# A change to a kernel

A Trainium2 kernel in raw Bass. Each change is traced through the code before it is run; then its result is given, and at the end why.

## The inputs

From the reference program:

~~~python
D_MODEL = 1024
BATCH = 1
SEQ = 1024
DEPTH = 1
GRID_W = 64
CTX_LEN = 256
H_A = 8
KV_A = 2
G_A = H_A // KV_A
DH_A = 64
WINDOW = 128
BLOCK = 128
BAND = BLOCK + 2 * WINDOW
H_B = 8
NOPE_B = 64
ROPE_B = 32
V_B = 64
Q_RANK = 384
KV_RANK = 256
MLA_SCALE = (NOPE_B + ROPE_B) ** -0.5
W_QA = H_A * DH_A
W_KA = KV_A * DH_A
W_VA = KV_A * DH_A
IN_WIDTHS = (W_QA, W_KA, W_VA, Q_RANK, KV_RANK, ROPE_B)
IN_DIM = sum(IN_WIDTHS)
SPLIT_POINTS = tuple(int(v) for v in np.cumsum(IN_WIDTHS)[:-1])
MIX_DIM = H_A * DH_A + H_B * V_B
N_EXPERTS = 16
CAP_FACTOR = 2
D_FF = 512
ROPE_BASE = 10000.0
EPS = 1e-6
CHUNK = 64
GDN_HEADS = 4
GDN_DK = 128
GDN_DV = 128
GDN_CONV = 4
ATT_HEADS = 8
ATT_DH = 64
ATT_BAND = 9
REL_CLIP = 128
D_FF_2 = 2816
FFN_CONV = 3
KEY_A = GDN_HEADS * GDN_DK
VAL_A = GDN_HEADS * GDN_DV
WIDTH_B = ATT_HEADS * ATT_DH
IN_SIZES = (KEY_A, KEY_A, VAL_A, VAL_A, GDN_HEADS, GDN_HEADS,
            WIDTH_B, WIDTH_B, WIDTH_B, D_MODEL, D_MODEL)
D_IN = sum(IN_SIZES)
def setup_inputs(seed=0):
    out = dict(first_inputs(seed))
    for name, value in second_inputs(seed + 1).items():
        if name != "x":
            out[name + "_2"] = value
    return out
def setup_inputs(seed=0):
    import zlib
    import numpy as np
    out = dict(_drawn_inputs(seed))
    spreads = {}
    factors = {'ctx': 2.696,
     'b_mod': 6.66,
     'norm_attn': 8.0,
     'norm_ffn': 6.896,
     'sink': 8.0,
     'q_norm': 8.0,
     'kv_norm': 8.0,
     'w_q_up': 2.856,
     'norm_mix_w_2': 4.714,
     'gdn_norm_w_2': 7.558,
     'norm_ffn_w_2': 13.36,
     'conv_ffn_b_2': 14.256,
     'norm_final_w_2': 7.48,
     'rel_bias_2': 3.419}
    for name, (base, spread) in spreads.items():
        noise = np.random.default_rng([zlib.crc32(name.encode()), seed]).standard_normal(out[name].shape)
        drawn = base * np.exp(spread * noise) if base else spread * noise
        out[name] = __import__('jax').numpy.asarray(drawn.astype(out[name].dtype))
    for name, factor in factors.items():
        out[name] = (out[name] * factor).astype(out[name].dtype)
    return out
~~~

## The kernel

This version passes the check below. Parts that the changes do not touch are left out, as marked.

~~~python
import numpy as np
import concourse.bass as bass
from concourse import mybir
F32 = mybir.dt.float32
BF16 = mybir.dt.bfloat16
U32 = mybir.dt.uint32
I32 = mybir.dt.int32
ALU = mybir.AluOpType
ACT = mybir.ActivationFunctionType
AX = mybir.AxisListType
P = 128
D = 1024
KD = D // P
SEQ, CTX = 1024, 256
NT, NC = SEQ // P, CTX // P
# ... lines 16 to 18 left out
NEG = -1e30
# ... lines 20 to 26 left out
NE, CAP, FF = 16, 128, 512
KF = FF // P
GH, GDK = 4, 128
CHUNK = 64
HS, DS = 8, 64
# ... lines 32 to 37 stand in the diff
    def put(self, ins):
        ins.then_inc(self.sem, 1)
        self.n += 1
    def wait(self):
        self.eng.wait_ge(self.sem, self.n)
    def __call__(self, ins):
        self.put(ins)
        self.wait()
class Core:
# ... lines 47 to 52 left out
    def sem(self, name):
        self.mine.append(self.nc.alloc_semaphore(name))
        return self.mine[-1]
    def kept_sem(self, name):
        return self.nc.alloc_semaphore(name)
# ... lines 58 to 61 left out
    def area(self, name, at, *shape, dtype=F32, parts=P):
        n = int(np.prod(shape)) * (2 if dtype == BF16 else 4) // 4
        assert at + n <= self.words, (name, at, n, self.words)
        return self.nc.alloc_sbuf_tensor_at(name, [parts, *shape], dtype, offset=self.base + 4 * at)
    def bank(self, b, n=BANK):
        return self.ps[:, BANK * b:BANK * b + n]
def transpose_groups(c, name, groups, ident):
    nc = c.nc
    tp, by_act, by_dve = (c.sem(f"{name}_{x}") for x in ("transposed", "out_act", "out_dve"))
    with nc.Block(no_gpsimd_drain=True) as block:
# ... lines 72 to 82 left out
        def _(act):
            for i in range(0, len(groups), 2):
                pieces, target, scale, shift = groups[i]
                act.wait_ge(tp, i + 1)
                src = c.ps[0:target.shape[0], BANK * (i % 8):BANK * (i % 8) + P * len(pieces)]
                nc.scalar.activation(target, src, ACT.Identity, scale=1.0 if scale is None else scale,
                                     bias=0.0 if shift is None else shift).then_inc(by_act, 1)
        @block.vector
        def _(dve):
            for i in range(1, len(groups), 2):
                pieces, target, scale, shift = groups[i]
                dve.wait_ge(tp, i + 1)
                src = c.ps[0:target.shape[0], BANK * (i % 8):BANK * (i % 8) + P * len(pieces)]
                if shift is not None:
                    ins = nc.vector.tensor_scalar(target, src, scale, shift, ALU.mult, ALU.add)
                elif scale is not None:
                    ins = nc.vector.tensor_scalar(target, src, scale, None, ALU.mult)
# ... lines 100 to 106 left out
def first_rows(c, k, d, x, later_x, ring, part):
# ... lines 108 to 110 left out
    squared, rooted, inverted, normed, turned, by_act, by_dve = (
        c.sem(f"rows_{s}") for s in ("squared", "rooted", "inverted", "normed", "turned", "by_act", "by_dve"))
    with nc.Block(no_gpsimd_drain=True) as block:
        @block.sync
        def _(sp):
# ... lines 116 to 123 left out
            for t in range(4):
                sp.dma_start(x[:, t, :], d["x"][0, P * t:P * t + P, :]).then_inc(k.tile_in[t], 16)
            sp.dma_start(k.w_in[0][:, :, :], d["w_in0"]).then_inc(k.w_in_in[0], 16)
            sp.wait_ge(sums, 3)
            for t in range(4, NT):
                sp.dma_start(later_x[:, t - 4, :], d["x"][0, P * t:P * t + P, :]).then_inc(k.tile_in[t], 16)
# ... lines 130 to 132 left out
        def _(act):
# ... lines 134 to 136 left out
            for t in range(4):
                act.wait_ge(k.tile_in[t], 16)
                if t:
                    act.wait_ge(squared, t)
                nc.scalar.activation(k.junk[:, :], x[:, t, :], ACT.Square, scale=D ** -0.5, accum_out=k.stat[:, 0, t:t + 1]).then_inc(squared, 1)
                act.wait_ge(squared, t + 1)
                nc.scalar.activation(k.stat[:, 1, t:t + 1], k.stat[:, 0, t:t + 1], ACT.Sqrt, bias=k.eps[:, 0:1]).then_inc(rooted, 1)
            act.wait_ge(scales, 1)
            for q in range(0, KD, 2):
                act.wait_ge(turned, q + 1)
                nc.scalar.activation(k.hT[:, q, 0:BANK], c.bank(q), ACT.Identity, scale=k.scale_a[:, q:q + 1],
# ... lines 148 to 168 left out
        def _(dve):
# ... lines 170 to 175 left out
            for t in range(4):
                dve.wait_ge(rooted, t + 1)
                nc.vector.reciprocal(k.stat[:, 2, t:t + 1], k.stat[:, 1, t:t + 1]).then_inc(inverted, 1)
                dve.wait_ge(inverted, t + 1)
                nc.vector.tensor_scalar(x[:, t, :], x[:, t, :], k.stat[:, 2, t:t + 1], None, ALU.mult).then_inc(normed, 1)
# ... lines 181 to 191 left out
def project_in(c, k, d, x, junk, slab, parts, ones):
# ... lines 193 to 195 left out
    mm, vec, copied, sq, scaled, sd, rs, link, turn = (c.sem(f"in_{s}") for s in
                                                       ("product", "rotated", "copied", "squares", "scaled", "root", "recip", "banks", "link"))
    squared, rooted, inverted, normed, turned, by_act, by_dve = (
        c.sem(f"late_rows_{s}") for s in ("squared", "rooted", "inverted", "normed", "turned", "by_act", "by_dve"))
# ... lines 200 to 213 left out
    with nc.Block(no_gpsimd_drain=True) as block:
        @block.sync
        def _(sp):
            for dst, src in k.late_constants:
                sp.dma_start(dst, src).then_inc(k.late_in, 16)
            for t in range(NT, NK):
                sp.dma_start(x[:, t - 4, :], d["ctx"][0, P * (t - NT):P * (t - NT) + P, :]).then_inc(k.tile_in[t], 16)
# ... lines 221 to 228 left out
        def _(pe):
            def turn(slot):
                for i in (2 * slot, 2 * slot + 1):
                    t0, n, q = groups[i]
                    pe.wait_ge(normed, t0 + n - 4)
                    if i >= 2:
                        pe.wait_ge((by_act, by_dve)[i % 2], i // 2)
                    for j in range(n):
                        last = nc.tensor.transpose(bank_of(i)[:, P * j:P * j + P], x[:, t0 - 4 + j, P * q:P * q + P], k.ident[:, :])
                    last.then_inc(turned, 1)
# ... lines 239 to 277 left out
        def _(dve):
# ... lines 279 to 316 left out
            def normed_rows(first, end):
                for t in range(first, end):
                    dve.wait_ge(rooted, t - 3)
                    nc.vector.reciprocal(k.stat[:, 2, t:t + 1], k.stat[:, 1, t:t + 1]).then_inc(inverted, 1)
                    dve.wait_ge(inverted, t - 3)
                    nc.vector.tensor_scalar(x[:, t - 4, :], x[:, t - 4, :], k.stat[:, 2, t:t + 1], None, ALU.mult).then_inc(normed, 1)
            def turned_out(slot):
                i = 2 * slot + 1
                dve.wait_ge(turned, i + 1)
                scale, shift = factors(i)
                nc.vector.tensor_scalar(target(i), bank_of(i), scale, shift, ALU.mult, ALU.add).then_inc(by_dve, 1)
# ... lines 328 to 356 left out
        def _(act):
            def squares(first, end):
                for t in range(first, end):
                    act.wait_ge(k.tile_in[t], 16)
                    if t > 4:
                        act.wait_ge(squared, t - 4)
                    nc.scalar.activation(junk[:, :], x[:, t - 4, :], ACT.Square, scale=D ** -0.5, accum_out=k.stat[:, 0, t:t + 1]).then_inc(squared, 1)
                    act.wait_ge(squared, t - 3)
                    nc.scalar.activation(k.stat[:, 1, t:t + 1], k.stat[:, 0, t:t + 1], ACT.Sqrt, bias=k.eps[:, 0:1]).then_inc(rooted, 1)
            def turned_out(slot):
                i = 2 * slot
                act.wait_ge(turned, i + 1)
                scale, shift = factors(i)
                nc.scalar.activation(target(i), bank_of(i), ACT.Identity, scale=scale, bias=shift).then_inc(by_act, 1)
            squares(4, NT)
            n_sq = 0
            for t in range(NK):
# ... lines 374 to 380 left out
                if t >= 2:
                    act.wait_ge(vec, 3 * (t - 1))
                    act.wait_ge(scaled, t - 1)
# ... lines 384 to 389 left out
                for a, n, s in parts:
                    if n_sq:
                        act.wait_ge(sq, n_sq)
                    nc.scalar.activation(junk[:, 0:n], raw[:, a:a + n], ACT.Square,
                                         scale=n ** -0.5, accum_out=k.lstat[:, 0, t, s:s + 1]).then_inc(sq, 1)
# ... lines 395 to 402 left out
                last.then_inc(scaled, 1)
# ... lines 404 to 470 left out
def attend_pairs(c, k, name, pairs, bufs, bias_in=None, before=None):
# ... lines 472 to 487 left out
    def second(u):
        return 2 * BANK if pairs[u].tiles <= 4 else 2 * BANK - P
    def scores(u, e, a, m):
        at = SET * BANK * (u % 2) + e * second(u) + a
        return c.ps[:, at:at + m]
    def both(u):
        at = SET * BANK * (u % 2)
# ... lines 495 to 508 left out
        at = BANK * (TURN + use_of_piece[g] % 2)
# ... lines 510 to 513 left out
    with nc.Block(no_gpsimd_drain=True) as block:
# ... lines 515 to 517 left out
        def _(pe):
            def turn(s, part):
                for g in of_pair[s][part]:
                    _, a, m, _, _ = pieces[g]
                    pe.wait_ge(evened, 2 * s + 1 + (a + m - 1) // pairs[s].tiles)
                    if use_of_piece[g] >= 2:
                        pe.wait_ge(*freed[use_of_piece[g] - 2])
                    for j in range(m):
                        last = nc.tensor.transpose(turn_bank(g, P * m)[:, P * j:P * j + P], tile_of(s, a + j), k.ident[:, :])
                    last.then_inc(turned, 1)
# ... lines 528 to 579 left out
        def _(dve):
# ... lines 581 to 588 left out
            for s in range(-2, n + 1):
                u = s + 2
                if u < n:
# ... lines 592 to 599 left out
                    else:
# ... lines 601 to 605 left out
                        for e in range(2):
                            step.put(nc.vector.tensor_tensor_reduce(out=pre[:, u % 2, e, 0:m], in0=scores(u, e, 0, m), in1=pair.bias[e],
                                                                    scale=1.0, scalar=NEG, op0=ALU.add, op1=ALU.max,
                                                                    accum_out=st[:, 0, e:e + 1]))
# ... lines 610 to 630 left out
        def _(act):
            for s in range(-2, n):
# ... lines 633 to 635 left out
                if u < n:
# ... lines 637 to 643 left out
                    for e in range(2):
                        nc.scalar.activation(prob[:, u % 3, e, 0:m], scores(u, e, 0, m) if pre is None else pre[:, u % 2, e, 0:m],
                                             ACT.Exp, bias=st[:, 1, e:e + 1], accum_out=st[:, 2, e:e + 1]).then_inc(exped, 1)
def attend_latent(c, k, name, heads, bufs, d):
# ... lines 648 to 656 left out
        at = W * (u % 2)
# ... lines 658 to 664 left out
        at = BANK * (TURN + (3 * u + i) % 2)
        return c.ps[:, at:at + P * PART[i][1]]
    def turned_out(eng, u, i):
        if i == 1:
            eng.wait_ge(out_dve, u + 1)
        else:
            eng.wait_ge(out_act, 2 * u + (1 if i == 0 else 2))
# ... lines 672 to 674 left out
    with nc.Block(no_gpsimd_drain=True) as block:
# ... lines 676 to 690 left out
        def _(pe):
            def turn(u, i):
                g = 3 * u + i
                if g >= 2:
                    turned_out(pe, (g - 2) // 3, (g - 2) % 3)
                a, m = PART[i]
                for j in range(m):
                    last = nc.tensor.transpose(turn_bank(u, i)[:, P * j:P * j + P], prob[:, u % 3, P * (a + j):P * (a + j) + P],
                                               k.ident[:, :])
                last.then_inc(turned, 1)
# ... lines 701 to 763 left out
        def _(act):
            for s in range(-2, n):
# ... lines 766 to 771 left out
                if u < n:
# ... lines 773 to 776 left out
                    nc.scalar.activation(prob[:, u % 3, :], scores(u), ACT.Exp, bias=st[:, 0, u % 2:u % 2 + 1],
                                         accum_out=st[:, 1, u % 2:u % 2 + 1]).then_inc(exped, 1)
# ... lines 779 to 781 left out
def first_attention(c, k, d, upto=99):
# ... lines 783 to 789 left out
    k.junk = k.tmp
    k.w_in_in = [c.sem(f"w_in_in{i}") for i in range(3)]
    k.w_out_in = [c.kept_sem(f"w_out_in{i}") for i in range(2)]
    k.late_in = c.sem("late_constants_in")
    k.tile_in = [c.kept_sem(f"tile_in{t}") for t in range(NK)]
# ... lines 795 to 873 left out
    k.w_out_gated = c.kept_sem("w_out_gated")
    attend_latent(c, k, "latent", heads, bufs, d)
def mix_and_route(c, k, d):
    nc = c.nc
    product, first_out, combined, w_summed, rows_summed, squared, rooted, inverted, normed, turned, h_by_act, h_by_dve, logits = (
        c.sem(f"mix_{s}") for s in ("product", "first_out", "combined", "w_summed", "rows_summed", "squared", "rooted", "inverted", "normed",
# ... lines 880 to 883 left out
    x1, xn, h2T, junk, stat = k.x1, k.xn, k.h2T, k.junk, k.stat
# ... lines 885 to 910 left out
    with nc.Block(no_gpsimd_drain=True) as block:
        @block.sync
        def _(sp):
            for t in range(NT):
                sp.dma_start(x1[:, t, :], d["x"][0, P * t:P * t + P, :]).then_inc(k.tile_in[t], 16)
# ... lines 916 to 961 left out
        def _(pe):
# ... lines 963 to 978 left out
            def turn(t):
                pe.wait_ge(normed, t + 1)
                if t:
                    pe.wait_ge(h_by_act, t)
                    pe.wait_ge(h_by_dve, t)
                for q in range(KD):
                    last = nc.tensor.transpose(c.ps[:, 4 * BANK + P * q:4 * BANK + P * q + P], xn[:, t % 4, P * q:P * q + P], k.ident[:, :])
                last.then_inc(turned, 1)
# ... lines 987 to 1048 left out
        def _(act):
            def turned_out(t):
                act.wait_ge(turned, t + 1)
                if t >= 2:
                    act.wait_ge(rated, t - 1)
                for q in range(4):
                    last = nc.scalar.activation(h2T[:, t % 2, q, :], c.ps[:, 4 * BANK + P * q:4 * BANK + P * q + P], ACT.Identity,
                                                scale=k.scale_f[:, q:q + 1], bias=k.mod[:, 16 + q, 0:1])
                last.then_inc(h_by_act, 1)
# ... lines 1058 to 1066 left out
            def roots(t):
                act.wait_ge(combined, complete(t))
                if t:
                    act.wait_ge(squared, t)
                nc.scalar.activation(junk[:, :], x1[:, t, :], ACT.Square, scale=D ** -0.5, accum_out=stat[:, 0, t:t + 1]).then_inc(squared, 1)
                act.wait_ge(squared, t + 1)
                nc.scalar.activation(stat[:, 1, t:t + 1], stat[:, 0, t:t + 1], ACT.Sqrt, bias=k.eps[:, 0:1]).then_inc(rooted, 1)
            for p in range(NPAIR):
# ... lines 1075 to 1078 left out
                if p:
                    turned_out(2 * p - 2)
                    turned_out(2 * p - 1)
                    routed_out(2 * p - 2)
                roots(2 * p)
                if p:
                    routed_out(2 * p - 1)
                roots(2 * p + 1)
            turned_out(NT - 2)
            exponents(0)
            turned_out(NT - 1)
# ... lines 1090 to 1099 left out
        def _(dve):
# ... lines 1101 to 1104 left out
            def turned_out(t):
                dve.wait_ge(turned, t + 1)
                if t >= 2:
                    dve.wait_ge(rated, t - 1)
                for q in range(4, 8):
                    last = nc.vector.tensor_scalar(h2T[:, t % 2, q, :], c.ps[:, 4 * BANK + P * q:4 * BANK + P * q + P], k.scale_f[:, q:q + 1],
                                                   k.mod[:, 16 + q, 0:1], ALU.mult, ALU.add)
                last.then_inc(h_by_dve, 1)
            def normed_tile(t):
                dve.wait_ge(rooted, t + 1)
                nc.vector.reciprocal(stat[:, 2, t:t + 1], stat[:, 1, t:t + 1]).then_inc(inverted, 1)
# ... lines 1116 to 1119 left out
                nc.vector.tensor_scalar(xn[:, t % 4, :], x1[:, t, :], stat[:, 2, t:t + 1], None, ALU.mult).then_inc(normed, 1)
# ... lines 1121 to 1143 left out
            low, high = slice(0, BANK), slice(BANK, D)
            for p in range(NPAIR):
                a, b, part = x1[:, 2 * p, :], x1[:, 2 * p + 1, :], k.mix_part[:, p % 2, :]
                if p:
                    turned_out(2 * p - 2)
                dve.wait_ge(k.tile_in[2 * p], 16 * 2)
                dve.wait_ge(product, made(p, 2))
                nc.vector.tensor_tensor(a[:, low], a[:, low], c.bank(0), ALU.add).then_inc(combined, 1)
                if p:
                    turned_out(2 * p - 1)
# ... lines 1154 to 1166 left out
                dve.wait_ge(k.tile_in[2 * p + 1], 16 * 2)
# ... lines 1168 to 1172 left out
                if p == NPAIR - 1:
                    turned_out(NT - 2)
                normed_tile(2 * p + 1)
            turned_out(NT - 1)
# ... lines 1177 to 1180 left out
            for r in range(NR):
                top, left = vals[:, 8 * r:8 * r + 8], affT[:, :] if r else c.bank(6)[0:32 + NE, :]
                step(nc.vector.max(top, left))
                step.put(nc.vector.max_index(idxs[:, 8 * r:8 * r + 8], top, left))
# ... lines 1185 to 1187 left out
            step.put(nc.vector.tensor_copy(rev[0][32:32 + NE, :], vals[32:32 + NE, ::-1]))
            step.put(nc.vector.tensor_copy(rev[1][32:32 + NE, :], idxs[32:32 + NE, ::-1]))
# ... lines 1190 to 1192 left out
            for b in range(2):
                step.put(nc.vector.tensor_copy(sel[:, b:4:2, :], c.bank(b)[:, 0:2 * NE].rearrange("p (i e) -> p i e", e=NE)))
            step.wait()
            step.put(nc.vector.tensor_tensor(k.valT[:, :], sel[:, 0, :], sel[:, 1, :], ALU.max))
            step.put(nc.vector.tensor_tensor(sel[:, 4, :], sel[:, 0, :], sel[:, 1, :], ALU.is_ge))
# ... lines 1198 to 1201 left out
def experts(c, k, d):
# ... lines 1203 to 1208 left out
    with nc.Block(no_gpsimd_drain=True) as block:
        @block.sync
        def _(sp):
# ... lines 1212 to 1217 left out
            for e in range(3, NE):
                sp.wait_ge(s["hidden"], e - 2)
                sp.dma_start(wg[e % 3][:, :, :], d["w_gate"][e]).then_inc(k.wg_in[e % 3], 16)
                sp.dma_start(wu[e % 3][:, :, :], d["w_up"][e]).then_inc(k.wg_in[e % 3], 16)
                sp.wait_ge(s["down"], e - 2)
# ... lines 1223 to 1228 stand in the diff
        def _(pool):
            def gather(e):
                nc.gpsimd.indirect_dma_start(out=x[:, e % 4, :], out_offset=None, in_=k.xn_dram,
                                             in_offset=bass.IndirectOffsetOnAxis(ap=k.idxT[:, e:e + 1], axis=0)
                                             ).then_inc(gathered[e % 4], 16)
# ... lines 1234 to 1290 left out
        def _(act):
            def turned(e):
# ... lines 1293 to 1295 left out
                for q in range(4, 8):
                    last = nc.scalar.activation(xT[:, e % 2, q, :], c.ps[:, P * q:P * q + P], ACT.Identity,
                                                scale=k.scale_f[:, q:q + 1], bias=k.mod[:, 16 + q, 0:1])
# ... lines 1299 to 1338 left out
                    result(e - 1)
            result(NE - 1)
def join_blocks(c, k, d, loads, x, xw, junk, stat, hT, w_z, w_ba, ring, ring_in, ba_rows, z, w_v, T, T3):
    nc = c.nc
    squared, weighed, weighed_sq, rooted, inverted, scaled, passed, rooted2, inverted2, normed, turned, by_act, by_dve = (
# ... lines 1344 to 1350 stand in the diff
    with nc.Block(no_gpsimd_drain=True) as block:
        @block.sync
# ... lines 1353 to 1359 stand in the diff
            for i in range(2):
                sp.dma_start(ring[i][:, :, :], d["w_feat"][i]).then_inc(ring_in[i], 16)
            for t in range(NT):
                sp.wait_ge(scaled, t + 1)
                sp.dma_start(k.x_dram[P * t:P * t + P, :], x[:, t, :]).then_inc(x_out[t], 16)
# ... lines 1365 to 1369 left out
            for t in range(NT):
                sp.wait_ge(x_out[t], 16)
# ... lines 1372 to 1375 left out
        def _(act):
            def roots(t):
                act.wait_ge(squared, t + 1)
                if t == 0:
                    act.wait_ge(warmed, 1)
                nc.scalar.activation(stat[:, 1, t:t + 1], stat[:, 0, t:t + 1], ACT.Sqrt, bias=k.eps[:, 0:1]).then_inc(rooted, 1)
            def roots2(t):
                act.wait_ge(passed, t + 1)
                nc.scalar.activation(stat[:, 5, t:t + 1], stat[:, 4, t:t + 1], ACT.Sqrt, bias=k.eps[:, 0:1]).then_inc(rooted2, 1)
            def turned_out(t):
                act.wait_ge(turned, t + 1)
                for q in range(4):
# ... lines 1388 to 1410 stand in the diff
                if t == 5:
                    act.wait_ge(ba_made, 1)
                    nc.scalar.activation(ba_rows[:, :, :], c.ps[:, 4 * BANK:6 * BANK].rearrange("p (b n) -> p b n", b=2), ACT.Identity).then_inc(ba_out, 1)
                if t == 6:
                    act.wait_ge(ba_picked, 1)
                    nc.scalar.activation(k.ba[:, :, :], c.bank(6)[:, 0:8 * NT].rearrange("p (t n) -> p t n", t=NT), ACT.Identity)
        @block.vector
        def _(dve):
            def first(t):
                dve.wait_ge(k.tile_in[t], 16 * 3)
                nc.vector.tensor_tensor(xw[:, t, :], x[:, t, :], k.norm_rows[:, :], ALU.mult).then_inc(weighed, 1)
            def second(t):
# ... lines 1423 to 1433 stand in the diff
                dve.wait_ge(inverted2, t + 1)
                dve.wait_ge(scaled, t + 1)
                nc.vector.tensor_scalar(xw[:, t, :], x[:, t, :], stat[:, 6, t:t + 1], None, ALU.mult).then_inc(normed, 1)
# ... lines 1437 to 1458 stand in the diff
            for t in range(NT):
                dve.wait_ge(x_out[t], 16)
            nc.vector.tensor_tensor(T[:, 0, :, :], B12, B11, ALU.subtract).then_inc(rows_summed, 1)
            dve.wait_ge(rows_summed, 1)
            nc.vector.tensor_tensor(T[:, 1, :, :], B22, T[:, 0, :, :], ALU.subtract).then_inc(rows_summed, 1)
# ... lines 1464 to 1471 left out
        def _(pe):
            def turn(t):
                pe.wait_ge(normed, t + 1)
                if t >= 2:
                    pe.wait_ge(by_act, t - 1)
                    pe.wait_ge(by_dve, t - 1)
                for q in range(KD):
                    last = nc.tensor.transpose(turned_at(t, q), xw[:, t, P * q:P * q + P], k.ident[:, :])
                last.then_inc(turned, 1)
            def gate(t):
                if t == 0:
                    pe.wait_ge(k.w_z_in, 16)
                pe.wait_ge(by_act, t + 1)
                pe.wait_ge(by_dve, t + 1)
                if t >= 4:
                    pe.wait_ge(copied, t - 3)
                for q in range(KD):
# ... lines 1489 to 1500 stand in the diff
                    pe.wait_ge(k.second_in, 16 * (len(loads) + 1))
                    for half in range(2):
                        for q in range(KD):
                            g = 32 * (q % 4)
                            last = nc.tensor.matmul(c.bank(4 + half)[g:g + 32, :], w_ba[:, q, :], hT[:, q, BANK * half:BANK * half + BANK],
# ... lines 1506 to 1513 left out
def first_experts(c, k, d):
    nc, F = c.nc, k.F
    k.x1 = c.area("x1", F + 9216, NT, D)
    k.xn = c.area("xn", F + 17408, 4, D)
    k.h2T = c.area("h2T", F + 21504, 2, KD, P)
    at = F + 23552
# ... lines 1520 to 1524 left out
    k.junk = c.area("route_junk", k.rope_at, D)
    k.gate_slab, k.gate_part = [c.area(f"gate_slab{i}", F + a, KD, BANK) for i, a in enumerate((1024, 5120))], [c.area("gate_part0", k.silu_rows_at + 392, BANK),
                                                                                                         c.area("gate_part1", k.rope_at + D, BANK)]
# ... lines 1528 to 1531 left out
    k.xn_dram = nc.dram_tensor("xn_rows", (SEQ, D), F32).ap()
    k.y_dram = nc.dram_tensor("expert_sums", (SEQ, D), F32).ap()
    k.norm_rows_in = c.kept_sem("norm_rows_in")
    k.wg_in, k.wd_in = [c.sem(f"wg_in{i}") for i in range(3)], [c.sem(f"wd_in{i}") for i in range(3)]
    k.expert_w = ([c.area(f"expert_wg{i}", F + a, KD, FF) for i, a in enumerate((25600, 38832, 5120))],
                  [c.area(f"expert_wu{i}", F + a, KD, FF) for i, a in enumerate((29696, 42928, 9216))],
                  [c.area(f"expert_wd{i}", F + a, KF, D) for i, a in enumerate((33792, 1024, 13312))])
    k.gathered = [c.sem(f"moe_gathered{i}") for i in range(4)]
    mix_and_route(c, k, d)
    gate = k.gate_a_at
    k.moe = (k.xn, c.area("expert_xT", F + 21504, 2, KD, P), c.area("expert_silu", gate, FF),
             c.area("expert_h", gate + 512, FF), c.area("expert_hT", k.silu_rows_at, KF, P),
             [c.area("expert_y0", F + 23552, D), c.area("expert_y1", F + 24576, D)])
# ... lines 1545 to 1550 stand in the diff
    x["pick16"] = (np.arange(P)[:, None] % 32 == np.arange(NE)[None, :]).astype(np.float32)
    for n in ("w_gate", "w_up", "w_down"):
        w = a[n][0]
        x[n] = np.ascontiguousarray(w.reshape(NE, w.shape[1] // P, P, w.shape[2]).transpose(0, 2, 1, 3))
    x["norm_final"] = rows(a["norm_final"])
class Filler:
# ... lines 1557 to 1564 left out
        at = max(self.points.values(), default=0)
# ... lines 1566 to 1583 left out
    def copy_out(self, act, key):
        nc = self.c.nc
        while 8 * (self.out + 1) <= self.points[key]:
# ... lines 1587 to 1595 left out
            nc.scalar.activation(to, self.c.bank(6 + half), ACT.Identity, scale=self.k.qb_scale[:, f:f + 1]).then_inc(self.copied, 1)
# ... lines 1597 to 1604 left out
def delta_features(c, k, d, hT, w, w_in, qv, kT, v_tile, acc, u, sq, T, T3, S, part, rows, w_v):
    nc = c.nc
    rows_out, picked = c.sem("feat_rows_out"), c.sem("feat_picked")
    made, w_summed, first_out, corner_out, combined, tapped, conv, ready, squared, summed = (
        c.sem(f"feat_{s}") for s in ("product", "w_summed", "first_out", "corner_out", "combined", "tapped", "convolved", "ready", "squared",
# ... lines 1610 to 1624 left out
        flat, at = qv[:, :, :, :, :].rearrange("p h t r n -> p (h t r n)"), 2 * P * (NT * h + t0) - CHUNK
# ... lines 1626 to 1639 left out
        at = (2 * f + g) * K + K - 1 - j
        return k.conv_taps[:, at:at + 1]
    with nc.Block(no_gpsimd_drain=True) as block:
# ... lines 1643 to 1648 left out
        def _(pool):
# ... lines 1650 to 1661 left out
            for f in range(N):
                if f < 4:
                    for g in range(2 * f, 2 * f + 2):
# ... lines 1665 to 1667 left out
                        nc.gpsimd.tensor_tensor(by_tile(sq[:, g % 2, :]), feature(g), feature(g), ALU.mult).then_inc(squared, 1)
                if f + 2 < N:
                    weight_sums(f + 2)
            pool.wait_ge(squared, 8)
        @block.tensor
        def _(pe):
            for f in range(N):
                pe.wait_ge(w_in[f % 2], 16 * (f // 2 + 1))
                for m in ORDER:
# ... lines 1677 to 1691 left out
                    if m == 5 and 1 <= f < 5:
                        pe.wait_ge(squared, 2 * f)
# ... lines 1694 to 1715 left out
        def _(act):
            for f in range(N):
# ... lines 1718 to 1731 left out
                for g in range(2):
# ... lines 1733 to 1735 left out
                    nc.scalar.activation(acc[:, g, :], u[:, g, :], ACT.Identity, scale=tap(f, g, 0)).then_inc(tapped, 1)
# ... lines 1737 to 1771 left out
def delta_tokens(c, k, d, hT, w_v, v, qv, kT, v_tile, kd, kbg, vb, rows, fill):
    nc = c.nc
    rows_link = c.sem("first_rows_link")
    linear, exped, logged, gated, sums, exponents, scaled = (c.sem(f"gates_{s}") for s in ("linear", "exp", "log", "gate", "sums", "exponents",
# ... lines 1776 to 1784 left out
    with nc.Block(no_gpsimd_drain=True) as block:
# ... lines 1786 to 1794 left out
        def _(pe):
            def turn(t):
                if t >= 2:
                    pe.wait_ge(used, 3 * (t - 1))
                for h in range(GH):
                    nc.tensor.transpose(c.bank(2 + 2 * (t % 2))[:, P * h:P * h + P], kT[:, h, P * t:P * t + P], k.ident[:, :])
                for h in range(GH):
                    i = 2 * P * (NT * h + t) - CHUNK
                    x = flat[:, i:i + P] if i > 0 else v_tile[:, :]
                    last = nc.tensor.transpose(c.bank(3 + 2 * (t % 2))[:, P * h:P * h + P], x, k.ident[:, :])
                last.then_inc(turned, 1)
# ... lines 1806 to 1827 left out
        def _(act):
# ... lines 1829 to 1836 left out
            for s, (r, scale, eps) in enumerate(((G_DQ, float(GDK), k.eps_q), (G_DK, 1.0, k.eps))):
                for i in range(2):
                    squares = c.bank(6)[:, 16 * (2 * s + i):16 * (2 * s + i) + 16].rearrange("p (j g b) -> p g b j", j=4, g=2)
# ... lines 1840 to 1847 left out
            nc.scalar.activation(k.chunk_decay[:, :, :], k.chunk_decay[:, :, :], ACT.Exp).then_inc(scaled, 1)
# ... lines 1849 to 1851 left out
        def _(dve):
# ... lines 1853 to 1876 left out
            dve.wait_ge(scaled, 1)
# ... lines 1878 to 1891 left out
def delta_inverse(c, k, qv, kT, kbg, vb, PT, w, fill, gates_turned):
    nc = c.nc
    spread, made, exps, exps_q, paired, at, placed, masked, one, base, t1, t1_out, z, sub, fin, uv_out, wt_out, link = (
        c.sem(f"inv_{s}") for s in ("spread", "made", "decay", "decay_q", "paired", "rows", "placed", "masked", "first", "base", "t1", "t1_out",
# ... lines 1896 to 2126 left out
def gated_norm(c, k, o, z, tmp, cols, oaT, loads, fill):
# ... lines 2128 to 2131 left out
    with nc.Block(no_gpsimd_drain=True) as block:
# ... lines 2133 to 2167 left out
        def _(act):
            act.wait_ge(sums, 1)
            nc.scalar.activation(cols[:, 1, :], cols[:, 0, :], ACT.Sqrt, scale=1.0 / GDK, bias=k.eps[:, 0:1]).then_inc(rooted, 1)
# ... lines 2171 to 2178 left out
def mix_branches(c, k, d, hT, aT, bT, big, small, S, T, Ta, Tb, part, pr, sig, w_o, x, slot, xn, norm_row, stat, junk, hT3, ffn_w, ffn_S, WT, copies):
# ... lines 2180 to 2182 left out
    made, rows_summed, w_summed, first_out, corner_out, combined, opened, scaled, mixed = (
        c.sem(f"branch_{s}") for s in ("product", "rows_summed", "w_summed", "first_out", "corner_out", "combined", "opened", "scaled", "mixed"))
    w_o_in, row_in = [c.sem(f"w_out_2_in{i}") for i in range(2)], c.sem("norm_row_in")
    w_o_summed, t_summed, made_o, copied_o, added = (c.sem(f"out_{s}") for s in ("w_summed", "t_summed", "product", "copied", "added"))
    squared, rooted, inverted, normed, turned, by_act, by_dve = (
        c.sem(f"x3_{s}") for s in ("squared", "rooted", "inverted", "normed", "turned", "by_act", "by_dve"))
# ... lines 2189 to 2246 left out
    with nc.Block(no_gpsimd_drain=True) as block:
        @block.sync
        def _(sp):
            def small_in(g):
                sp.dma_start(small[g % 2][:, :, :], d["w_branch"][g - G]).then_inc(s_in[g % 2], 16)
            def row(t):
                sp.dma_start(x[:, slot[t], :], k.x_dram[P * t:P * t + P, :]).then_inc(k.tile_in[t], 16)
# ... lines 2254 to 2284 left out
        def _(pool):
# ... lines 2286 to 2309 left out
            for i, n in ((0, 0), (1, 1), (2, 3)):
                pool.wait_ge(squared, n + 1)
# ... lines 2312 to 2323 left out
        def _(pe):
            def turn(n):
                pe.wait_ge(normed, n + 1)
                if n:
                    pe.wait_ge(by_act, n)
                    pe.wait_ge(by_dve, n)
                for q in range(KD):
                    last = nc.tensor.transpose(c.ps[:, 4 * BANK + P * q:4 * BANK + P * q + P], xn[:, n % 4, P * q:P * q + P], k.ident[:, :])
                last.then_inc(turned, 1)
# ... lines 2333 to 2398 left out
        def _(act):
            def turned_out(n):
                t = TILES[n]
                act.wait_ge(turned, n + 1)
                nc.scalar.activation(hT3[:, 0:4, P * t:P * t + P], c.bank(4).rearrange("p (q n) -> p q n", q=4), ACT.Identity).then_inc(by_act, 1)
            for g in range(N):
# ... lines 2405 to 2409 left out
                if g > G:
                    act.wait_ge(scaled, 2 * (g - G))
# ... lines 2412 to 2424 left out
            for n in range(NT + 1):
                if n < NT:
                    t = TILES[n]
                    act.wait_ge(added, tile_done(n))
                    if n:
                        act.wait_ge(squared, n)
                    nc.scalar.activation(junk[:, :], x[:, slot[t], :], ACT.Square, scale=D ** -0.5, accum_out=stat[:, 0, t:t + 1]).then_inc(squared, 1)
                    act.wait_ge(squared, n + 1)
                    nc.scalar.activation(stat[:, 1, t:t + 1], stat[:, 0, t:t + 1], ACT.Sqrt, bias=k.eps[:, 0:1]).then_inc(rooted, 1)
# ... lines 2434 to 2438 left out
        def _(dve):
# ... lines 2440 to 2449 left out
            def scale(g, f):
# ... lines 2451 to 2455 left out
                nc.vector.tensor_tensor(sig[:, at, :], sig[:, at, :], pr[:, f, :], ALU.mult).then_inc(scaled, 1)
            def add(g, f):
                at = 2 * (g - 12) + f
                dve.wait_ge(scaled, 2 * (g - G) + f + 1)
                nc.vector.tensor_tensor(sig[:, at, :], sig[:, at, :], sig[:, 8 + at, :], ALU.add).then_inc(mixed, 1)
            def normed_tile(n):
                t = TILES[n]
                dve.wait_ge(rooted, n + 1)
                nc.vector.reciprocal(stat[:, 2, t:t + 1], stat[:, 1, t:t + 1]).then_inc(inverted, 1)
# ... lines 2465 to 2471 left out
            def turned_out(n):
                t = TILES[n]
                dve.wait_ge(turned, n + 1)
                nc.vector.tensor_copy(hT3[:, 4:8, P * t:P * t + P], c.bank(5).rearrange("p (q n) -> p q n", q=4)).then_inc(by_dve, 1)
# ... lines 2476 to 2483 left out
            def out_sums(i, first):
                at, part = USED * i, copies[:, i % 2, :]
                near, far = ([x[:, slot[PAIRS * a + i], H * b:H * b + H] for b in range(2)] for a in range(2))
                if first:
# ... lines 2488 to 2492 left out
                    dve.wait_ge(k.tile_in[i], 16 * 4)
# ... lines 2494 to 2505 left out
                    dve.wait_ge(k.tile_in[PAIRS + i], 16 * 4)
# ... lines 2507 to 2900 left out
def ffn_down(c, k, d, act_rows, last_rows, w, sums, x, stat, junk, out):
# ... lines 2902 to 2904 left out
    used, a_summed, b_summed, made, added, squared, meaned, rooted, inverted, scaled, stored = (
        c.sem(f"down_{s}") for s in ("used", "a_summed", "b_summed", "product", "added", "squared", "mean", "root", "inverse", "scaled",
# ... lines 2907 to 2934 left out
    with nc.Block(no_gpsimd_drain=True) as block:
        @block.sync
        def _(sp):
            for f in range(2 * N - 2, 2 * N):
                sp.dma_start(k.act_dram[f], last_rows[f % 2]).then_inc(rows_out, 16)
            for s in range(RING, STEPS):
# ... lines 2941 to 2943 left out
                if s == RING + 3:
# ... lines 2945 to 2947 left out
                    for t in range(NT):
                        sp.dma_start(x[:, t, :], k.x_dram[P * t:P * t + P, :]).then_inc(k.tile_in[t], 16)
                    sp.dma_start(k.norm_rows2[:, :], d["norm_final_2"]).then_inc(k.norm_rows_in, 16)
            for t in range(NT - 1):
                sp.wait_ge(scaled, t + 1)
                sp.dma_start(out[0, P * t:P * t + P, :], x[:, t, :]).then_inc(stored, 16)
            for half in range(2):
                sp.wait_ge(scaled, NT + half)
# ... lines 2956 to 3007 left out
        def _(dve):
# ... lines 3009 to 3013 left out
            def add(p, t):
                if p == 0:
                    for a in (0, 1):
                        dve.wait_ge(k.tile_in[4 * a + t], 16 * k.turn_down)
# ... lines 3018 to 3023 left out
            def mean(t):
                dve.wait_ge(squared, {0: 2 * t + 2, 1: 8 + 4 + t % 4 + 1}[t // 4])
                nc.vector.tensor_tensor(stat[:, 2, t:t + 1], stat[:, 0, t:t + 1], stat[:, 1, t:t + 1], ALU.add).then_inc(meaned, 1)
            def scale(t):
                dve.wait_ge(rooted, t + 1)
                nc.vector.reciprocal(stat[:, 4, t:t + 1], stat[:, 3, t:t + 1]).then_inc(inverted, 1)
                dve.wait_ge(inverted, t + 1)
                for a, b in ((0, D),) if t < NT - 1 else ((0, H), (H, D)):
                    nc.vector.scalar_tensor_tensor(x[:, t, a:b], x[:, t, a:b], stat[:, 4, t:t + 1], k.norm_rows2[:, a:b], ALU.mult,
                                                   ALU.mult).then_inc(scaled, 1)
            for s in range(STEPS):
# ... lines 3035 to 3041 left out
                if p == 5 and 4 <= j < 8:
                    mean(j - 4)
                    scale(j - 4)
            for t in range(4):
                add(6, t)
                mean(t + 4)
                scale(t + 4)
        @block.scalar
        def _(act):
            def square(t, b):
                nc.scalar.activation(junk[:, :], x[:, t, H * b:H * b + H], ACT.Square, scale=D ** -0.5,
                                     accum_out=stat[:, b, t:t + 1]).then_inc(squared, 1)
            def root(t):
                act.wait_ge(meaned, t + 1)
                nc.scalar.activation(stat[:, 3, t:t + 1], stat[:, 2, t:t + 1], ACT.Sqrt, bias=k.eps[:, 0:1]).then_inc(rooted, 1)
            for t in range(4):
                act.wait_ge(added, added_upto(4, t))
                for b in range(2):
                    if t or b:
                        act.wait_ge(squared, 2 * t + b)
                    square(t, b)
                root(t)
            for t in range(4, 8):
                act.wait_ge(added, added_upto(5, t - 4))
                act.wait_ge(squared, 8 + t - 4)
                square(t, 0)
            for t in range(4, 8):
                act.wait_ge(added, added_upto(6, t - 4))
                act.wait_ge(squared, 12 + t - 4)
                square(t, 1)
                root(t)
def second_block(c, k, d, out):
    nc = c.nc
    at = [k.F2]
    def put(name, *shape, dtype=F32):
        n = int(np.prod(shape)) * (2 if dtype == BF16 else 4) // 4
        t = c.area("s_" + name, at[0], *shape, dtype=dtype)
        at[0] += -(-n // 8) * 8
        return t
    loads = []
    def loaded(name, *shape, dtype=F32):
        t = put(name, *shape, dtype=dtype)
        loads.append((t[:], d[name]))
        return t
    k.tri, k.same, k.first_half, k.second_half = (loaded(n, P) for n in ("tri", "same", "first_half", "second_half"))
# ... lines 3087 to 3093 stand in the diff
    k.gates, k.chunk_decay = put("gates", 16, NT * GH), put("chunk_decay", 2, NT * GH)
    k.ba, k.cols = put("ba", NT, 2 * GH), put("cols", 2, NT * GH)
    k.second_in, k.n_second = c.sem("second_in"), len(loads)
    A = at[0]
    assert A <= k.F
    k.x_dram = nc.dram_tensor("x_rows", (SEQ, D), F32).ap()
# ... lines 3100 to 3106 left out
    top = c.words - NT * D
    assert M == k.F + 5680
# ... lines 3109 to 3113 left out
    join_blocks(c, k, d, loads, k.x2, c.area("x2_weighed", top - NT * D, NT, D),
                c.area("junk2", M + 16384, 2, D), c.area("join_stat", M + 18432, 7, NT), hT, k.w_z, w_ba, ring, ring_in,
# ... lines 3116 to 3142 left out
    h_in = [c.sem("band_v_in"), c.kept_sem("bias_in")]
# ... lines 3144 to 3180 left out
    x_2, k.ffn_summed = c.area("x_2", M + 18432, NT, D), c.sem("ffn_w_summed")
    first_sums = x_2[:, 0:3, :].rearrange("p i (f q n) -> p i f q n", f=2, n=P)
    mix_branches(c, k, d, hT, k.oaT, obT, big, small, c.area("gate_sums", M + 31104, 3, 4, P), c.area("gate_rows", M + 16384, 3, 4, BANK),
                 c.area("a_rows", M + 22528, 3, 2, BANK), c.area("b_rows", M + 19456, 3, 2, BANK), k.tmp[:, 0:BANK],
                 c.area("branch_out", M + 29056, 2, SEQ), c.area("sigmoids", M, 16, SEQ), [c.area(f"w_out_2_{i}", A + 4096 * i, KD, BANK) for i in range(2)],
                 x_2, (0, 4, 5, 6, 1, 2, 3, 7), c.area("xn_2", M + 26624, 4, D), c.area("norm_row_2", M + 30720, D),
                 k.stat, k.tmp, hT3, raw[0], first_sums,
# ... lines 3188 to 3196 left out
    assert X + 6144 + 4096 == M + 8192 and U + 4096 <= E - 6144
# ... lines 3198 to 3210 left out
    x = c.area("x_3", M + 16384, NT, D)
    k.norm_rows2 = c.area("norm_rows2", U, D)
    ffn_down(c, k, d, act_rows, [acc[:, fi, 0, :] for fi in range(2)], down, c.area("down_sums", E - 6144, 4, BANK), x,
             c.area("down_stat", U + D + BANK, 5, NT), c.area("junk4", U + D, BANK), out)
def layout_second(x, a):
# ... lines 3216 to 3226 left out
    x["norm_mix"], x["norm_ffn2"] = columns(a["norm_mix_w"][0]), rows(a["norm_ffn_w"][0])
    x["w_branch"] = np.concatenate([column_pairs(a["w_branch_a"][0]), column_pairs(a["w_branch_b"][0])], 0)
    x["w_out_2"] = np.stack([by_rows(a["w_out"][0][:, 0:BANK]), by_rows(a["w_out"][0][:, BANK:D])], 0)
# ... lines 3230 to 3251 left out
def constants(c, k, d):
    at = [0]
    def put(name, *shape, dtype=F32, parts=P):
        n = int(np.prod(shape)) * (2 if dtype == BF16 else 4) // 4
        t = c.area(name, at[0], *shape, dtype=dtype, parts=parts)
        at[0] += -(-n // 8) * 8
        return t
    k.constants, k.late_constants = [], []
    k.eps, k.stat, k.tmp = put("eps", 1), put("stat", 3, NK), put("tmp", D)
# ... lines 3261 to 3366 left out
~~~

## The check

Each version is built for the chip and then run in the instruction-level simulator with its race detector on. The run must end, and the outputs must be finite and agree with the reference within bounds. A version can fail by a data race, a semaphore race, a deadlock, NaN or inf, wrong values, a read of memory that it has not written, or a refusal by the build. The simulator fills memory that was never written with NaN and refuses most reads of bytes that still belong to an earlier tile. The race detector takes semaphore waits and drains, with what follows from them, as order. Queue order serves between TensorE's matmuls and transposes, except in the row-tile case below; on another engine it does not order a compute instruction's write after an earlier compute instruction's read, whatever the distance. It also counts as data races, when nothing orders them, two engines on one PSUM bank and 32-partition quadrant, reads included; two matmuls from different row tiles of one tiling mode into one bank and quadrant; and two Pool instructions in which different Q7 cores both read or both write the same 16 partitions, the cores being counted from each operand's start partition. A wait on an engine's compute instruction covers its earlier compute instructions. Most reads of SBUF or PSUM bytes last written under another tensor's name are refused, padding included.

## Change 1, to the kernel above

~~~diff
--- before.py
+++ after.py
@@ -32,6 +32,7 @@
 LEAD = 512
 FF2 = 2816
 NF2 = FF2 // P
+NORM_MIX = 2424
 class Chain:
     def __init__(self, eng, sem):
         self.eng, self.sem, self.n = eng, sem, 0
@@ -1223,6 +1224,7 @@
                 sp.dma_start(wd[e % 3][:, :, :], d["w_down"][e]).then_inc(k.wd_in[e % 3], 16)
             sp.wait_ge(s["hidden"], NE - 1)
             sp.dma_start(k.w_z[:, :, :], d["w_z"]).then_inc(k.w_z_in, 16)
+            sp.dma_start(k.norm_mix[:, :], d["norm_mix"]).then_inc(k.norm_mix_in, 16)
             sp.wait_ge(s["y_added"], 16 * NE)
             sp.dma_start(k.x2[:, 0, :], k.y_dram[0:P, :]).then_inc(k.tile_in[0], 16)
         @block.gpsimd
@@ -1344,7 +1346,7 @@
         c.sem(f"join_{s}") for s in ("squared", "weighed", "weighed_squared", "rooted", "inverted", "scaled", "passed", "rooted2", "inverted2",
                                      "normed", "turned", "by_act", "by_dve"))
     warmed = c.sem("join_warmed")
-    x_out, mix_in = [c.sem(f"x2_out{i}") for i in range(NT)], c.sem("norm_mix_in")
+    x_out = [c.sem(f"x2_out{i}") for i in range(NT)]
     rows_summed, ba_made, ba_out, ba_picked = c.sem("z_rows_summed"), c.sem("ba_made"), c.sem("ba_out"), c.sem("ba_picked")
     product, copied, gated, stored = (c.sem(f"z_{s}") for s in ("product", "copied", "weighed", "stored"))
     B11, B12, B21, B22 = (hT[:, 4 * a:4 * a + 4, BANK * b:BANK * b + BANK] for a in range(2) for b in range(2))
@@ -1353,7 +1355,6 @@
         def _(sp):
             for t in range(1, NT):
                 sp.dma_start(x[:, t, :], k.y_dram[P * t:P * t + P, :]).then_inc(k.tile_in[t], 16)
-            sp.dma_start(k.norm_mix[:, :], d["norm_mix"]).then_inc(mix_in, 16)
             for dst, src in loads:
                 sp.dma_start(dst, src).then_inc(k.second_in, 16)
             sp.dma_start(w_ba[:, :, :], d["w_ba"]).then_inc(k.second_in, 16)
@@ -1388,23 +1389,26 @@
                     last = nc.scalar.activation(hT[:, q, P * t:P * t + P], turned_at(t, q), ACT.Identity, scale=k.norm_mix[:, q:q + 1])
                 last.then_inc(by_act, 1)
             nc.scalar.activation(stat[:, 1, 0:1], k.eps[:, 0:1], ACT.Sqrt).then_inc(warmed, 1)
-            for t in range(NT + 3):
+            def squares(t):
+                act.wait_ge(k.tile_in[t], 16 * 3)
+                if t:
+                    act.wait_ge(squared, t)
+                nc.scalar.activation(junk[:, 0, :], x[:, t, :], ACT.Square, scale=D ** -0.5, accum_out=stat[:, 0, t:t + 1]).then_inc(squared, 1)
+                roots(t)
+                act.wait_ge(weighed, t + 1)
+                if t:
+                    act.wait_ge(weighed_sq, t)
+                nc.scalar.activation(junk[:, 1, :], xw[:, t, :], ACT.Square, scale=D ** -0.5, accum_out=stat[:, 3, t:t + 1]).then_inc(weighed_sq, 1)
+            squares(0)
+            roots2(0)
+            squares(1)
+            act.wait_ge(k.norm_mix_in, 16)
+            for t in range(2, NT + 2):
+                if t < NT + 1:
+                    roots2(t - 1)
                 if t < NT:
-                    act.wait_ge(k.tile_in[t], 16 * 3)
-                    if t:
-                        act.wait_ge(squared, t)
-                    nc.scalar.activation(junk[:, 0, :], x[:, t, :], ACT.Square, scale=D ** -0.5, accum_out=stat[:, 0, t:t + 1]).then_inc(squared, 1)
-                    roots(t)
-                    act.wait_ge(weighed, t + 1)
-                    if t:
-                        act.wait_ge(weighed_sq, t)
-                    nc.scalar.activation(junk[:, 1, :], xw[:, t, :], ACT.Square, scale=D ** -0.5, accum_out=stat[:, 3, t:t + 1]).then_inc(weighed_sq, 1)
-                if 1 <= t < NT + 1:
-                    roots2(t - 1)
-                if t >= 3:
-                    if t == 3:
-                        act.wait_ge(mix_in, 16)
-                    turned_out(t - 3)
+                    squares(t)
+                turned_out(t - 2)
             for t in range(NT):
                 act.wait_ge(product, t + 1)
                 nc.scalar.activation(z[:, t], c.bank(t % 4).rearrange("p (h n) -> p h n", h=GH), ACT.Silu).then_inc(copied, 1)
@@ -1423,11 +1427,11 @@
                 dve.wait_ge(rooted, t + 1)
                 nc.vector.reciprocal(stat[:, 2, t:t + 1], stat[:, 1, t:t + 1]).then_inc(inverted, 1)
                 dve.wait_ge(inverted, t + 1)
-                dve.wait_ge(weighed, t + 1)
-                nc.vector.tensor_scalar(x[:, t, :], xw[:, t, :], stat[:, 2, t:t + 1], None, ALU.mult).then_inc(scaled, 1)
                 dve.wait_ge(weighed_sq, t + 1)
                 nc.vector.scalar_tensor_tensor(stat[:, 4, t:t + 1], stat[:, 3, t:t + 1], stat[:, 2, t:t + 1], stat[:, 2, t:t + 1],
                                                ALU.mult, ALU.mult).then_inc(passed, 1)
+                dve.wait_ge(weighed, t + 1)
+                nc.vector.tensor_scalar(x[:, t, :], xw[:, t, :], stat[:, 2, t:t + 1], None, ALU.mult).then_inc(scaled, 1)
             def third(t):
                 dve.wait_ge(rooted2, t + 1)
                 nc.vector.reciprocal(stat[:, 6, t:t + 1], stat[:, 5, t:t + 1]).then_inc(inverted2, 1)
@@ -1437,22 +1441,24 @@
             def turned_out(t):
                 dve.wait_ge(turned, t + 1)
                 if t == 0:
-                    dve.wait_ge(mix_in, 16)
+                    dve.wait_ge(k.norm_mix_in, 16)
                 for q in range(4, KD):
                     last = nc.vector.tensor_scalar(hT[:, q, P * t:P * t + P], turned_at(t, q), k.norm_mix[:, q:q + 1], None, ALU.mult)
                 last.then_inc(by_dve, 1)
             nc.vector.memset(k.ones[:, :], 1.0)
             nc.vector.memset(k.eps_q[:, :], EPS * GDK)
             dve.wait_ge(k.norm_rows_in, 16)
-            for t in range(NT + 3):
+            first(0)
+            second(0)
+            third(0)
+            first(1)
+            for t in range(2, NT + 2):
                 if t < NT:
                     first(t)
-                if 1 <= t < NT + 1:
+                if t < NT + 1:
                     second(t - 1)
-                if 2 <= t < NT + 2:
-                    third(t - 2)
-                if t >= 3:
-                    turned_out(t - 3)
+                    third(t - 1)
+                turned_out(t - 2)
             dve.wait_ge(by_act, NT)
             dve.wait_ge(by_dve, NT)
             dve.wait_ge(weighed_sq, NT)
@@ -1489,12 +1495,10 @@
                     last = nc.tensor.matmul(c.bank(t % 4), hT[:, q, P * t:P * t + P], w_z[:, q, :], start=q == 0, stop=q == KD - 1)
                 last.then_inc(product, 1)
             turn(0)
-            turn(1)
             for t in range(NT):
                 gate(t)
-                if t < 3:
-                    turn(2 * t + 2)
-                    turn(2 * t + 3)
+                for n in ((1, 2), (3, 4), (5, 6), (7,), (), (), (), ())[t]:
+                    turn(n)
                 if t == 5:
                     pe.wait_ge(by_act, NT)
                     pe.wait_ge(by_dve, NT)
@@ -1545,6 +1549,7 @@
     k.norm_rows = k.tmp
     k.x2 = c.area("x2", c.words - NT * D, NT, D)
     k.w_z, k.w_z_in = c.area("w_z", F + 5680, KD, 512), c.kept_sem("w_z_in")
+    k.norm_mix, k.norm_mix_in = c.area("norm_mix", NORM_MIX, KD), c.kept_sem("norm_mix_in")
     experts(c, k, d)
 def layout_experts(x, a):
     x["w_router"] = by_rows(np.pad(a["w_router"][0], ((0, 0), (0, 32 - NE))))
@@ -3087,7 +3092,8 @@
     k.mask_up, k.level = loaded("mask_up", GH * CHUNK, dtype=BF16), loaded("level", 6, CHUNK)
     k.tri_c, k.ident_c = loaded("tri_c", CHUNK), loaded("ident_c", CHUNK)
     k.pick4, k.pick8 = loaded("pick4", 4), loaded("pick8", 8)
-    k.norm_mix = put("norm_mix", KD)
+    assert at[0] == NORM_MIX
+    at[0] += KD
     k.conv_taps, k.ffn_taps = loaded("conv_taps", 12 * 4), loaded("ffn_taps", 2 * NF2 * 4)
     k.dt_bias, k.a_log, k.gdn_norm, k.qb_scale = loaded("dt_bias", GH), loaded("a_log", GH), loaded("gdn_norm", GDK), loaded("qb_scale", 8)
     k.ones, k.eps_q, k.a_exp = put("ones", P), put("eps_q", 1), put("a_exp", GH)
~~~

### Trace

1. Hunks in order.
 - `NORM_MIX = 2424`: a fixed word offset.
 - `experts`, sync: a DMA of `d["norm_mix"]` into `k.norm_mix`, +16 on `k.norm_mix_in`, after `hidden >= NE - 1` and the `w_z` DMA.
 - `join_blocks`: `mix_in` and its DMA are gone.
 - Scalar queue: `squares(t)` is split out; two tiles go ahead of the loop, and `turned_out` lags by 2 instead of 3.
 - Vector `second`: `passed` is issued before `scaled`. The vector loop runs `third(t - 1)` right after `second(t - 1)`.
 - PE: one `turn` before the gates, then the tuple `((1, 2), (3, 4), (5, 6), (7,), ...)`.
 - `first_experts`: area `norm_mix` and a kept semaphore.
 - `second_block`: `put("norm_mix", KD)` becomes an assert and a skip of 8 words.

2. Does the assert hold? The puts from `k.F2` are tri, same, first_half and second_half, 4 x 128 = 512 words. mask_up is 256 bf16 = 128 words and level is 384. tri_c and ident_c are 128 together; pick4 and pick8 round to 8 each. The sum is 1168, so `at[0] == 2424` needs `k.F2 == 1256`. In `constants`, eps takes 8, stat 30 rounded to 32 and tmp 1024, which is 1064. The remaining 192 words are in left-out lines; 1256 is a multiple of 8 and fits a 128-word identity plus 64. The value is consistent but not proven. `at[0] += KD` adds 8, exactly the old put's rounding, so every later area keeps its address.

3. Who owns words 2424 to 2431 during `experts`? They lie above `k.F2`, where first-block tables sit. `experts` still uses `expert_silu` and `expert_h` at `k.gate_a_at`, `expert_hT` at `k.silu_rows_at`, and idxT, valT, scale_f and mod. Their offsets are left out. The rope space holds at least D + 512 = 1536 words (`route_junk`, then `gate_part1` at `k.rope_at + D`), both finished in `mix_and_route`. If it begins within roughly 1100 words above 1256, it covers 2424. This is the one new access the printed lines do not settle.

4. Who else writes those bytes before the join reads them? The join's `loads` go to the other put areas, which do not include the skipped 8 words. `k.ones` and `k.eps_q` come after 2432. `k.norm_rows` is tmp, below 1064. `x2` is at the top. The tensor is written and read under the same name, `norm_mix`. Nothing printed overlaps it between the DMA and the `turned_out` calls.

5. Semaphore `k.norm_mix_in`: one DMA gives 16, and both readers wait 16. The Trainium skill's DMA page says that only the full 16 means all data has landed. It is a `kept_sem`, as `w_z_in` is, and likewise crosses from `experts` to the join. `mix_in` has no wait left: the scalar one moved before the loop, the vector one stays in `turned_out(0)`.

6. Start of the queues by hand. Vector: first(0) gives weighed 1. Scalar squares(0): squared 1, rooted 1, weighed >= 1, weighed_sq 1. Vector second(0): rooted 1, weighed_sq 1, giving passed 1, scaled 1. Scalar roots2(0): passed 1, rooted2 1. Vector third(0): normed 1, then first(1): weighed 2. Scalar squares(1) can finish. PE turn(0) gives turned 1. No cycle so far.

7. Trip t = 2. Vector first(2), second(1) needs rooted 2 and weighed_sq 2, both from squares(1). third(1) needs rooted2 2, from scalar roots2(1), which needs passed 2, already issued by second(1). Scalar squares(2) has weighed 3 from first(2). Both `turned_out(0)` need turned 1. by_act and by_dve become 1, and gate(0) goes once `w_z` is in.

8. Does the PE order starve the other queues? turn(1) needs normed 2 (trip 2). turn(2) needs normed 3 and by 1; normed 3 comes in trip 3 before the vector `turned_out(1)`, whose turned 2 came from turn(1). gate(1) needs by 2. Middle: turn(4) needs normed 5 from trip 5, preceded by vector `turned_out(2)`, needing turned 3 only; scalar roots2(4) in trip 5 follows the same. turn(4) also needs by 3, from trip 4. turn(6) needs normed 7 in trip 7, after `turned_out(4)`, which needs turned 5, given by turn(4).

9. End. After gate(3), turn(7) needs normed 8 (trip 8), after `turned_out(5)`, turned 6, and by 6 from trip 7. `turned_out(6)` is trip 8 and `turned_out(7)` trip 9. gate(4) waits copied 1, which the scalar queue gives only after `turned_out(7)`; that needs turned 8, and turn(7) stands before gate(4). The tuple covers 1 to 7 once each, all of them before `gate(4)`, so nothing hangs.

10. PSUM. turn(t) waits `by_act >= t - 1` and `by_dve >= t - 1`, so tile t - 2 is out before its slot is rewritten. The map `turned_at` is left out, yet the two-deep wait matches a two-slot map and is untouched. Gates write banks 0 to 3 with copied t - 3 guarding reuse. The matmuls into banks 4 and 5 at t == 5 wait for by_act and by_dve at NT, so all transposes have been read.

11. Hazards from reordering `second`. The write of `x[:, t, :]` follows the scalar Square's read (rooted t + 1 follows squared t + 1) and first(t)'s read (weighed t + 1 is still ahead of it). third(t) overwrites `xw[:, t, :]` after scaled t + 1 (the reader on Vector) and weighed_sq t + 1 (the reader on Scalar, waited in second). The stat read-after-write uses inverted t + 1, which matters because the Trainium skill's VectorE page says the drain does not make a same-engine read-after-write safe.

12. Scalar buffers: `junk[:, 0]` waits squared t and `junk[:, 1]` waits weighed_sq t, as before. roots2(t) waits passed t + 1. Ranges: squares 0-7, roots2 0-7, second and third 0-7, turned_out 0-7.

13. Weighing. Schedule, counts and hazards in the join close on printed lines, apart from the left-out map `turned_at`. The riskiest new access is the early DMA to word 2424. Its stay in the join is closed by `at[0] += KD`, but its freedom inside `experts` rests on left-out offsets. If those words belonged to a live expert buffer, the result would be a race or a refused read. The forecast is a pass with that doubt left open.

Verdict before the run: it passes the check (chance of passing: 77 in 100).

### Result

The version passed the check. It also gave the right result on a Trainium2 chip.

## Why change 1 passed

A near version deadlocked:

~~~text
DeadlockException: Deadlock detected!
simulate(): machine quiescent with 57 timeline(s) still parked — deadlock:
  core 0 I-10075: parked on SemWait { wait: SyncWait { sync_type: semaphore, id: 129, ant_name: Some("join_turned"), wait_mode: sem_ge_imm, wait_value: Some(7), wait_reg: None }, receive_overhead_ns: 8 }
  core 0 I-10253: parked on SemWait { wait: SyncWait { sync_type: semaphore, id: 129, ant_name: Some("join_turned"), wait_mode: sem_ge_imm, wait_value: Some(7), wait_reg: None }, receive_overhead_ns: 7 }
[cut]
~~~

From that version to this one:

~~~diff
--- before.py
+++ after.py
@@ -1498,8 +1498,6 @@
             for t in range(NT):
                 gate(t)
-                if t == 0:
-                    turn(1)
-                if t < NT - 2:
-                    turn(t + 2)
+                for n in ((1, 2), (3, 4), (5, 6), (7,), (), (), (), ())[t]:
+                    turn(n)
                 if t == 5:
                     pe.wait_ge(by_act, NT)
~~~

The PE queue runs in order, so a `turn` behind a blocked gate cannot start. The place that could most easily break is `gate(4)`: for `t >= 4` it waits `copied` at `t - 3`, here 1. The scalar queue gives the first `copied` only after its main loop, whose last trip is `turned_out(7)`, which needs `turned` at 8. All eight `turn` calls must therefore stand before `gate(4)`. The tuple `((1, 2), (3, 4), (5, 6), (7,), (), (), (), ())[t]` puts `turn(7)` right after `gate(3)`.

The near version issued `turn(1)` after `gate(0)` and `turn(t + 2)` after each gate while `t < NT - 2`. Before `gate(4)` it had issued `turn(0)` to `turn(5)`, so `turned` stopped at 6. `turn(6)` stood behind `gate(4)`. Two instructions are parked on `join_turned` at 7, the value that `turned_out(6)` waits for; likely they are the scalar and vector copies. That parking keeps `copied` at 0, and the cycle closes.

The rule comes from the code's waits and per-engine queue order. The message confirms the value 7 but does not print the PE's own wait. On the chip this version gave the right result; no chip run of the near version is shown.

The trace in hindsight. Step 9 decided it: "`gate(4)` waits copied 1, which the scalar queue gives only after `turned_out(7)`", with `turn(7)` ahead of that gate. Steps 6 to 8 recount correctly. Steps 2 and 3 rested on left-out lines: the 192 words are inferred (the identity plus 64 is a guess), and the owners of words 2424 to 2431 during `experts` are not printed. The pass shows that the assert held, and that the check met no race or refused read at the early `norm_mix` DMA. The chip's right result agrees, without showing the offsets.

To carry over. When a change reorders calls on an in-order queue, find the first call whose wait is met only after another engine's whole loop, and count that everything the loop needs from this queue is issued before it.
